# A change to a kernel

A Trainium2 kernel in Tile. Each change is traced through the code before it is run; then its result is given, and at the end why.

## The inputs

From the reference program:

~~~python
D_MODEL = 1024
BATCH = 1
SEQ = 256
DEPTH = 1
RET_HEADS = 8
RET_QK_DIM = 64
RET_V_DIM = 128
RET_CHUNK = 128
ROPE_BASE = 10000.0
MOBA_HEADS = 8
MOBA_HEAD_DIM = 64
MOBA_BLOCK = 256
MOBA_TOPK = 3
MOBA_Q_CHUNK = 32
REL_BUCKETS = 32
REL_MAX_DIST = 2048
PEER_HEADS = 8
PEER_N_KEYS = 128
PEER_N_EXPERTS = PEER_N_KEYS * PEER_N_KEYS
PEER_QUERY_DIM = 256
PEER_TOPK = 16
PEER_TOKEN_CHUNK = 128
NORM_EPS = 1e-6
NEG_INF = -1e30
RET_QK_W = RET_HEADS * RET_QK_DIM
RET_V_W = RET_HEADS * RET_V_DIM
MOBA_W = MOBA_HEADS * MOBA_HEAD_DIM
IN_SIZES = (RET_QK_W, RET_QK_W, RET_V_W, RET_V_W, MOBA_W, MOBA_W, MOBA_W, D_MODEL, D_MODEL)
IN_WIDTH = sum(IN_SIZES)
kernel_name = "hybrid_retention_moba_peer_layer"
_drawn_inputs = setup_inputs
def setup_inputs(seed: int = 0) -> dict:
    key = jax.random.key(seed)
    ks = jax.random.split(key, 14)
    f32 = jnp.float32
    nrm = lambda k, shape, scale: jax.random.normal(k, shape, f32) * scale
    return {
        "x": nrm(ks[0], (BATCH, SEQ, D_MODEL), 1.0),
        "mix_norm_g": 1.0 + nrm(ks[1], (DEPTH, D_MODEL), 0.1),
        "w_in": nrm(ks[2], (DEPTH, D_MODEL, IN_WIDTH), D_MODEL ** -0.5),
        "ret_w_branch": nrm(ks[3], (DEPTH, RET_V_W, D_MODEL), RET_V_W ** -0.5),
        "moba_q_gain": 1.0 + nrm(ks[4], (DEPTH, MOBA_HEAD_DIM), 0.1),
        "moba_k_gain": 1.0 + nrm(ks[5], (DEPTH, MOBA_HEAD_DIM), 0.1),
        "moba_w_branch": nrm(ks[6], (DEPTH, MOBA_W, D_MODEL), MOBA_W ** -0.5),
        "rel_bias": nrm(ks[7], (REL_BUCKETS, MOBA_HEADS), 0.5),
        "w_out": nrm(ks[8], (DEPTH, D_MODEL, D_MODEL), D_MODEL ** -0.5),
        "ffn_norm_g": 1.0 + nrm(ks[9], (DEPTH, D_MODEL), 0.1),
        "peer_w_q": nrm(ks[10], (DEPTH, D_MODEL, PEER_HEADS * PEER_QUERY_DIM), D_MODEL ** -0.5),
        "peer_sub_keys": nrm(ks[11], (DEPTH, PEER_HEADS, 2, PEER_N_KEYS, PEER_QUERY_DIM // 2), (PEER_QUERY_DIM // 2) ** -0.5),
        "peer_u": nrm(ks[12], (DEPTH, PEER_N_EXPERTS, D_MODEL), D_MODEL ** -0.5),
        "peer_v": nrm(ks[13], (DEPTH, PEER_N_EXPERTS, D_MODEL), D_MODEL ** -0.5),
    }
def setup_inputs(seed=0):
    import zlib
    import numpy as np
    out = dict(_drawn_inputs(seed))
    spreads = {}
    factors = {'moba_q_gain': 6.11,
     'moba_k_gain': 5.314,
     'ffn_norm_g': 8.0,
     'peer_w_q': 3.923,
     'peer_sub_keys': 3.931,
     'peer_u': 4.33,
     'peer_v': 3.913}
    for name, (base, spread) in spreads.items():
        noise = np.random.default_rng([zlib.crc32(name.encode()), seed]).standard_normal(out[name].shape)
        drawn = base * np.exp(spread * noise) if base else spread * noise
        out[name] = __import__('jax').numpy.asarray(drawn.astype(out[name].dtype))
    for name, factor in factors.items():
        out[name] = (out[name] * factor).astype(out[name].dtype)
    return out
~~~

## The kernel

This version passes the check below. Parts that the changes do not touch are left out, as marked.

~~~python
import math
from contextlib import ExitStack
from functools import partial
import numpy as np
import concourse.bass as bass
import concourse.tile as tile
from concourse import mybir
from concourse._compat import with_exitstack
F32 = mybir.dt.float32
F32R = mybir.dt.float32r
BF16 = mybir.dt.bfloat16
F16 = mybir.dt.float16
I16 = mybir.dt.int16
I32 = mybir.dt.int32
U32 = mybir.dt.uint32
AF = mybir.ActivationFunctionType
OP = mybir.AluOpType
AX = mybir.AxisListType
P = 128
S = 256
NT = S // P
D = 1024
KC = D // P
H = 8
NK = 128
NE = NK * NK
NG = 64
NXP = 16
NXG = 4
NXV = 1
NX = NXP * NXG
NA = S - NG - NX
ND = S - NG - NXP * NXV
RING = 6
GATHER_V = 0.65
GATHER = 1.04
GATHER_G = 1.14
RAWS = 6
AHEAD = 4
TAHEAD = 2
BUDGET_Q = 1.7
BUDGET = 1.5
GSTEP = 1.92
LAG_G = 2
SCRATCH = 88
TOPK = 16
HELD = [0, 1, 2, 8, 14, 21] + list(range(26, 62, 6)) + [61, 66]
HELD0 = 2
FOLD = 48
NPRE = 18
STEP = 7
PRE0 = 14
PERIOD = 3
TURN = ()
WARM = 8
GROW = 96
SK = 16
NP = H * TOPK
NJ = NP // 2
NU = NJ + NX
NV = NJ + NXP * NXV
PLAIN = [6 + 10 * i for i in range(6)]
EPS = 1e-6
NEG = -1e30
LOWEST = -3.4e38
CAND = [(0, 1, TOPK), (1, 1, 8), (2, 2, 5), (4, 4, 3), (8, 8, 1)]
COFF = np.concatenate([[0], np.cumsum([a * b for _, a, b in CAND])]).tolist()
NCAND = COFF[-1]
@with_exitstack
def layer_kernel(ctx, tc, x, mix_norm_g, w_in, ret_w_branch, moba_q_gain, moba_k_gain, moba_w_branch,
                 rel_bias, w_out, ffn_norm_g, peer_w_q, peer_sub_keys, peer_u, peer_v,
                 c_rope, c_decay, c_col, c_bucket, out, dbg=None):
    nc = tc.nc
    V, A, G, T = nc.vector, nc.scalar, nc.gpsimd, nc.tensor
    ctx.enter_context(tc.manual_schedule())
    cp = ctx.enter_context(tc.tile_pool(name="cp", bufs=1))
    rg = ctx.enter_context(tc.tile_pool(name="rg", bufs=1))
    hp_ = ctx.enter_context(tc.tile_pool(name="hp", bufs=1))
    psum = ctx.enter_context(tc.tile_pool(name="ps", bufs=1, space=bass.MemoryType.PSUM))
    dr = ctx.enter_context(tc.tile_pool(name="dr", bufs=1, space=bass.MemoryType.DRAM))
    def dump(name, t):
        if dbg is not None and name in dbg:
            nc.sync.dma_start(dbg[name], t)
    def acc(i):
        return psum.tile([P, 512], F32, name="acc", tag=f"acc{i}", bufs=2)
    def side():
        return psum.tile([P, 512], F32, name="side", bufs=4)
    raw_ring = rg.tile([P, RAWS, 1024], F32, name="raw_ring")
    raw_count = [0]
    def raw_tile(n=1):
        i = raw_count[0] % RAWS
        raw_count[0] += n
        assert i + n <= RAWS
        return raw_ring[:, i] if n == 1 else raw_ring[:, i:i + n]
    def hi_tile(dt=F32R):
        return rg.tile([P, 1024], dt, name="rhi_", tag="rhi", bufs=4)
    def lo_tile(dt=F32R):
        return rg.tile([P, 1024], dt, name="rlo_", tag="rlo", bufs=4)
    x_flat = x.rearrange("b s d -> (b s) d")
    out_flat = out.rearrange("b s d -> (b s) d")
    def row(src):
        return bass.AP(tensor=src.tensor, offset=src.offset, ap=[[0, P], [1, D]])
    tasks = []
    def add(gen, front=False):
        tasks.insert(0, gen) if front else tasks.append(gen)
    def advance(g):
        try:
            next(g)
            return True
        except StopIteration:
            tasks.remove(g)
            return False
    def pump(n=3):
        for g in list(tasks)[:n]:
            if g in tasks:
                advance(g)
    def finish(g):
        while g in tasks:
            advance(g)
    def split_to(hi, lo, src, engine=V):
        A.activation(hi, src, AF.Copy)
        engine.tensor_tensor(lo, src, hi.bitcast(F32), op=OP.subtract)
    def rsqrt_(pool, a, shape, name):
        y = pool.tile(shape, F32, name=name + "y", bufs=2)
        m = minus_half if len(shape) == 2 else minus_half.rearrange("p (a b) -> p a b", a=shape[1])
        G.tensor_tensor(y, a, m[:, :shape[1]], op=OP.pow)
        return y
    xt = cp.tile([P, NT, D], F32, name="xt", tag="b8")
    nc.sync.dma_start(xt[:, 0, :512], x_flat[:P, :512])
    nc.scalar.dma_start(xt[:, 0, 512:], x_flat[:P, 512:])
    h2 = cp.tile([P, D], F32, name="h2", tag="h2")
    r2 = cp.tile([P, NT], F32, name="r2")
    x1d = dr.tile([P, NT, D], F32, name="x1d")
    h2x = dr.tile([NX, D], F32, name="h2x")
    h2y = dr.tile([NXG, H, NXP, D], F32, name="h2y")
    eix = dr.tile([NXG, H, NXP, TOPK], I32, name="eix")
    gx = [dr.tile([NXG, H, NXP, TOPK], F32, name=f"gx{i}") for i in range(2)]
    hTf = cp.tile([P, KC, NA], F32, name="hTf", tag="hTf")
    hh = [hp_.tile([P, 4, S], F32R, name="hh", bufs=2) for _ in range(2)]
    hl = [hp_.tile([P, 4, S], F32R, name="hl", bufs=2) for _ in range(2)]
    turned = dr.tile([NPRE, P, D], F32, name="turned")
    ident = cp.tile([P, P], F32, name="ident")
    iota = cp.tile([P, P], F32, name="iota")
    minus_half = cp.tile([P, NT * H], F32, name="minus_half")
    c1 = ExitStack()
    ap = c1.enter_context(tc.tile_pool(name="ap", bufs=1, side="right"))
    wk = c1.enter_context(tc.tile_pool(name="wk", bufs=1, side="right"))
    def t4(shape, name, dt=F32):
        return wk.tile(shape, dt, name=name, tag="t4", bufs=3)
    def t2(shape, name):
        return wk.tile(shape, F32, name=name, tag="t2", bufs=4)
    pieces = []
    def unit(src, kc, n0, lhs, mode, epilogue, before=None):
        u = {"lhs": lhs, "kc": kc, "mode": mode, "epi": epilogue, "before": before, "o": None}
        for k0 in range(0, kc, 2):
            pieces.append((u, src, k0, n0))
    raws, splits = {}, {}
    def load(i):
        if i < len(pieces):
            u, src, k0, n0 = pieces[i]
            raws[i] = raw_tile()
            nc.sync.dma_start(raws[i].rearrange("p (k n) -> p k n", k=2),
                              src[k0 * P:(k0 + 2) * P, n0:n0 + 512].rearrange("(k p) n -> p k n", p=P))
    def cut(i, engine=V):
        if i < len(pieces):
            hi, lo = hi_tile(), lo_tile()
            split_to(hi, lo, raws.pop(i), engine)
            splits[i] = (hi, lo)
    def products(i):
        u, src, k0, n0 = pieces[i]
        hi, lo = splits.pop(i)
        kc = u["kc"]
        if k0 == 0:
            if u["before"]:
                u["before"]()
            u["o"] = [acc(i) for i in range(2)]
        o = u["o"]
        lh, ll = u["lhs"]
        def parts(j):
            k, n = k0 + j, slice(j * 512, (j + 1) * 512)
            return k, lh[k // 4][:, k % 4, :], ll[k // 4][:, k % 4, :], hi[:, n], lo[:, n]
        if u["mode"] == "nat":
            for t in range(NT):
                s = slice(t * P, (t + 1) * P)
                for j in range(2):
                    k, xh, xl, wh, wl = parts(j)
                    T.matmul(o[t], xh[:, s], wh, start=(k == 0), stop=False)
                    T.matmul(o[t], xh[:, s], wl, start=False, stop=False)
                    T.matmul(o[t], xl[:, s], wh, start=False, stop=(k == kc - 1))
        else:
            for j in range(2):
                k, xh, xl, wh, wl = parts(j)
                for b in range(4):
                    s = slice(b * P, (b + 1) * P)
                    d = o[b // 2][:, (b % 2) * S:(b % 2 + 1) * S]
                    T.matmul(d, wh[:, s], xh, start=(k == 0 and b % 2 == 0), stop=False, skip_group_check=True)
                    T.matmul(d, wh[:, s], xl, start=False, stop=False, skip_group_check=True)
                    T.matmul(d, wl[:, s], xh, start=False, stop=(k == kc - 1), skip_group_check=True)
        if k0 + 2 == kc:
            g = u["epi"](o)
            add(g, front=True)
            advance(g)
    jp = wk.tile([P, P], I32, name="jp")
    warm = wk.tile([P, 1], F32, name="warm")
    gain1 = ap.tile([P, D], F32, name="gain1", tag="b4a")
    ones = wk.tile([P, P], F32, name="ones")
    nc.scalar.dma_start(gain1[GROW:GROW + 1], mix_norm_g)
    nc.sync.dma_start(xt[:, 1, :], x_flat[P:, :])
    early = ([ap.tile([P, D], F32, name="eraw"), h2],
             [ap.tile([P, D], F32, name="eT"), hTf.rearrange("p k t -> p (k t)")[:, :D]])
    rb = ap.tile([33, H], F32, name="rb")
    rbl = ap.tile([32, H], F32, name="rbl")
    bk = t2([33, 384], "bk")
    bias = ap.tile([P, H, S], F32, name="bias", tag="b8d")
    skew = dr.tile([SK, H, 384], F32, name="skew")
    rope = ap.tile([P, NT, 2, 64], F32, name="rope")
    col = ap.tile([P, 2, H], F32, name="col")
    gain = ap.tile([P, 2], F32, name="gain")
    decay = ap.tile([P, H, P], F32, name="decay", tag="b4b")
    grow2 = ap.tile([P, D], F32, name="grow2")
    ss1 = wk.tile([P, NT], F32, name="ss1")
    ss2 = ap.tile([P, 2, NT], F32, name="ss2")
    def transposed(src, dst, t, scale=1.0):
        p = side()
        for c in range(4):
            T.transpose(p[:, c * P:(c + 1) * P], src[:, c * P:(c + 1) * P], ident)
        A.activation(dst[:, :, t * P:(t + 1) * P], p.rearrange("p (c q) -> p c q", c=4), AF.Copy, scale=scale)
    mqk = [ap.tile([P, 4, S], F32, name=f"mqk{i}", tag="b4" + "de"[i]) for i in range(2)]
    mv = ap.tile([P, NT, 512], F32, name="mv", tag="b4a")
    rqk = [ap.tile([P, 4, S], F32, name=f"rqk{i}", tag="b4" + "fg"[i]) for i in range(2)]
    rqdT = ap.tile([P, 4, P], F32, name="rqdT")
    kdec = ap.tile([P, 512], F32, name="kdec")
    rv = [ap.tile([P, D], F32, name=f"rv{i}", tag="b4" + "hi"[i]) for i in range(2)]
    kv = ap.tile([P, 4, S], F32, name="kv", tag="b4c")
    ret = ap.tile([P, NT, D], F32, name="ret")
    ah = [ap.tile([P, 4, S], F32R, name="ah")]
    al = [ap.tile([P, 4, S], F32R, name="al")]
    def qk_norm(which):
        def epi(o):
            ss = wk.tile([P, NT, H], F32, name="qkss", bufs=2)
# ... lines 241 to 260 left out
    def rotary(which):
        def epi(o):
# ... lines 263 to 277 left out
            x_ = 1 - which
            dst = kdec if which else t2([P, 512], "rqd")
            G.tensor_tensor(dst.rearrange("p (h d) -> p h d", h=H), rs[x_].rearrange("p (h d) -> p h d", h=H),
                            col[:, x_, :, None].to_broadcast([P, H, 64]), op=OP.mult)
# ... lines 282 to 284 left out
            for t in range(NT):
                transposed(rs[t], rqk[which], t)
                yield
            if not which:
                transposed(dst, rqdT, 0)
                yield
        return epi
    def copy_out(dst, j):
        def epi(o):
            for t in range(NT):
                A.activation(dst[t][:, 512 * j:512 * (j + 1)], o[t], AF.Copy)
            yield
        return epi
    def attention():
        ssum = wk.tile([P, NT, H], F32, name="ssum")
        for t in range(NT):
            w = (t + 1) * P
            pr = wk.tile([P, H, S], F32, name="pr")
# ... lines 303 to 315 left out
            sm = wk.tile([P, H], F32, name="smx")
# ... lines 317 to 321 left out
            rs = wk.tile([P, H], F32, name="rs")
# ... lines 323 to 325 left out
            for kt in range(t + 1):
# ... lines 327 to 334 left out
                for i in range(H):
                    h = 2 * (i % 4) + i // 4
                    T.matmul(po[:, h * 64:(h + 1) * 64], prT[:, i, :], mv[:, kt, h * 64:(h + 1) * 64],
                             start=(kt == 0 and i == 0), stop=(kt == t), skip_group_check=True)
            at = t2([P, 512], "at")
            for c in range(2):
# ... lines 341 to 351 left out
    def mv_epi(o):
        for t in range(NT):
            A.activation(mv[:, t, :], o[t], AF.Copy)
        add(att)
        yield
    def retention():
# ... lines 358 to 365 left out
        for t in range(NT):
# ... lines 367 to 377 left out
            st6 = wk.tile([P, H, 6], F32, name="st6")
            mvv = wk.tile([P, H, 2], F32, name="mvv")
            va = wk.tile([P, H], F32, name="va")
            nm = wk.tile([P, H], F32, name="nm")
            os_ = [side() for _ in range(2)]
            for c in range(2):
                for j in range(4):
                    h = 2 * j + c
                    T.matmul(os_[c][:, j * P:(j + 1) * P], st[:, 4 * c + j, :], rv[t][:, h * P:(h + 1) * P],
                             start=(j == 0), stop=(t == 0), skip_group_check=True)
            for j in range(4 if t else 0):
                for c in range(2):
                    b = slice(c * 64, (c + 1) * 64)
# ... lines 391 to 408 left out
    def rv_epi(o):
        for t in range(NT):
            A.activation(rv[t][:, 512:1024], o[t], AF.Copy)
        add(rtn)
        yield
    def gated():
        for t in range(NT):
            for q in range(2):
                p = side()
                for c in range(4):
                    k = 4 * q + c
                    T.transpose(p[:, c * P:(c + 1) * P], ret[:, t, k * P:(k + 1) * P], ident)
                split_to(rh[q][:, :, t * P:(t + 1) * P], rl[q][:, :, t * P:(t + 1) * P],
                         p.rearrange("p (c q) -> p c q", c=4))
                yield
# ... lines 424 to 440 left out
    def by_token(a):
        return a[:, :4, :].rearrange("p k t -> p (k t)").rearrange("p (t n) -> p t n", t=NT)
    def merge_gate(dst, j):
        def epi(o):
            if j == 0:
                for t in range(NT):
                    A.activation(by_token(dst)[:, t], o[t], AF.Sigmoid)
                return
            for b in range(2):
                k = 4 * j + 2 * b
                A.activation(dst[:, k:k + 2, :], o[b].rearrange("p (a t) -> p a t", a=2), AF.Sigmoid)
            yield
        return epi
    def branch_b(j):
        def epi(o):
            if j == 0:
                for t in range(NT):
                    V.tensor_tensor(by_token(sb)[:, t], by_token(sb)[:, t], o[t], op=OP.mult)
                return
            for b in range(2):
                k = 4 * j + 2 * b
                V.tensor_tensor(sb[:, k:k + 2, :], sb[:, k:k + 2, :], o[b].rearrange("p (a t) -> p a t", a=2),
                                op=OP.mult)
            yield
        return epi
# ... lines 466 to 486 left out
                split_to(mh[j][:, 2 * b:2 * b + 2, :], ml[j][:, 2 * b:2 * b + 2, :], m)
            yield
        return epi
    hTd_parts = []
    def residual(j):
        def epi(o):
            xg = []
            for t in range(NT):
                c = slice(512 * j, 512 * (j + 1))
                V.tensor_tensor(xt[:, t, c], xt[:, t, c], o[t], op=OP.add)
            for t in range(NT):
                c = slice(512 * j, 512 * (j + 1))
                a = t2([P, 512], "xg")
                V.tensor_tensor(a, xt[:, t, c], grow2[:, c], op=OP.mult)
                sq = t2([P, 512], "sq2")
                A.activation(sq, xt[:, t, c], AF.Square, accum_out=ss2[:, j, t:t + 1])
                xg.append(a)
            yield
            yield
            for t in range(NT):
                p = side()
                for c in range(4):
                    T.transpose(p[:, c * P:(c + 1) * P], xg[t][:, c * P:(c + 1) * P], ident)
                split_to(qk_h[j][:, :, t * P:(t + 1) * P], qk_l[j][:, :, t * P:(t + 1) * P],
                         p.rearrange("p (c q) -> p c q", c=4))
            if j == 0:
                return
            nc.gpsimd.dma_start(x1d, xt)
            V.tensor_tensor(ss2[:, 0], ss2[:, 0], ss2[:, 1], op=OP.add)
            V.tensor_scalar(ss2[:, 0], ss2[:, 0], 1.0 / D, EPS, op0=OP.mult, op1=OP.add)
            G.tensor_tensor(r2, ss2[:, 0], minus_half[:, :NT], op=OP.pow)
            yield
            V.scalar_tensor_tensor(h2, xt[:, 0, :], r2[:, 0:1], grow2, op0=OP.mult, op1=OP.mult)
            hn = t4([P, D], "hn2")
            V.scalar_tensor_tensor(hn, xt[:, 1, :], r2[:, 1:2], grow2, op0=OP.mult, op1=OP.mult)
            yield
            hp = t4([P, D], "hp")
            A.activation(hp.rearrange("p (k g i) -> p g k i", k=KC, g=4), hn.rearrange("p (g k i) -> p g k i", k=KC, g=4),
                         AF.Copy)
            for src, t0, n0, n in ((h2, NG, P, NA - P), (hn, 0, 0, P)):
                for q in range(2 if n else 0):
                    k = slice(4 * q, 4 * q + 4)
                    p = side()
                    for c in range(4):
                        T.transpose(p[:, c * P:(c + 1) * P], src.rearrange("p (i k) -> p k i", k=KC)[:, 4 * q + c], ident)
                    pv = p.rearrange("p (c q) -> p c q", c=4)[:, :, t0:t0 + n]
                    A.activation(hTf[:, k, n0:n0 + n], pv, AF.Copy)
                yield
            for q in range(2):
                p = side()
                for c in range(4):
                    T.transpose(p[:, c * P:(c + 1) * P], hp[:, (4 * q + c) * P:(4 * q + c + 1) * P], ident)
                hTd_parts.append(p)
            yield
            nc.gpsimd.dma_start(h2x, h2[P - NX:])
            nc.gpsimd.dma_start(h2[NG:], h2[:NG])
            yield
            for n in range(NXG):
                src = h2x[NXP * ((n - NXV) % NXG):][:NXP]
                nc.gpsimd.dma_start(h2y[n].rearrange("h i d -> i h d"), src[:, None, :].to_broadcast([NXP, H, D]))
                yield
        return epi
    def queries(q):
        def epi(o):
            qT = scratch[:, 4096:5120].rearrange("p (j t) -> p j t", j=4)
            for b in range(2):
                A.activation(qT[:, 2 * b:2 * b + 2, :], o[b].rearrange("p (a t) -> p a t", a=2), AF.Copy)
            yield
            if q == 0:
                yield
                yield
                assert sk_task not in tasks
            if q == 3:
                for c in range(TAHEAD):
                    transpose_u(c)
            for t in range(NT):
                p = side()
                for j in range(4):
                    T.matmul(p[:, j * P:(j + 1) * P], qT[:, j, t * P:(t + 1) * P], skT[:, 4 * q + j, :],
                             start=True, stop=True)
                n0 = 512 * (2 * q + t)
                s_sb = scratch[:, n0:n0 + 512].rearrange("p (j i) -> p j i", j=4)
                A.activation(s_sb, p.rearrange("p (j i) -> p j i", j=4), AF.Copy, scale=r2[:, t:t + 1])
                (chain if t == 0 else topk_rest).append(topk(t, q, s_sb))
            yield
        return epi
    att, rtn, gtd = attention(), retention(), gated()
    w0 = w_in[0]
    hx = (hh, hl)
    unit(w0, KC, 3072, hx, "nat", qk_norm(0))
    unit(w0, KC, 3584, hx, "nat", qk_norm(1))
    unit(w0, KC, 4096, hx, "nat", mv_epi)
    unit(w0, KC, 0, hx, "nat", rotary(0))
    unit(w0, KC, 512, hx, "nat", rotary(1))
    unit(w0, KC, 1024, hx, "nat", copy_out(rv, 0))
    unit(w0, KC, 1536, hx, "nat", rv_epi)
    sa = ap.tile([P, KC, S], F32, name="sa")
    sb = ap.tile([P, KC, S], F32, name="sb", tag="b8d")
    unit(w0, KC, 4608, hx, "nat", merge_gate(sa, 0))
    unit(w0, KC, 5120, hx, "T", merge_gate(sa, 1))
    unit(w0, KC, 5632, hx, "nat", merge_gate(sb, 0), before=lambda: finish(att))
    unit(w0, KC, 2048, hx, "nat", swish(0))
    unit(w0, KC, 2560, hx, "nat", swish(1))
    unit(w0, KC, 6144, hx, "T", merge_gate(sb, 1))
    rh = [ap.tile([P, 4, S], F32R, name=f"rh{i}", tag="b4" + "de"[i]) for i in range(2)]
    rl = [ap.tile([P, 4, S], F32R, name=f"rl{i}", tag="b4" + "fg"[i]) for i in range(2)]
    unit(moba_w_branch[0], 4, 0, (ah, al), "nat", branch_b(0))
    unit(moba_w_branch[0], 4, 512, (ah, al), "T", branch_b(1), before=lambda: finish(gtd))
    mh = [ap.tile([P, 4, S], F32R, name=f"mh{i}", tag="b4" + "hi"[i]) for i in range(2)]
    ml = [ap.tile([P, 4, S], F32R, name=f"ml{i}", tag="b4" + "ca"[i]) for i in range(2)]
    unit(ret_w_branch[0], KC, 0, (rh, rl), "nat", branch_a(0))
    unit(ret_w_branch[0], KC, 512, (rh, rl), "T", branch_a(1))
    unit(w_out[0], KC, 0, (mh, ml), "nat", residual(0))
    unit(w_out[0], KC, 512, (mh, ml), "nat", residual(1))
    n_mixer = len(pieces)
    qk_h = [hp_.tile([P, 4, S], F32R, name="hh", bufs=2) for _ in range(2)]
    qk_l = [hp_.tile([P, 4, S], F32R, name="hl", bufs=2) for _ in range(2)]
    for q in range(4):
        unit(peer_w_q[0], KC, 512 * q, (qk_h, qk_l), "T", queries(q))
    def load_rows(tab, c):
        r = raw_tile()
        nc.sync.dma_start(r, tab[0, c * P:(c + 1) * P, :])
        return r
    u_raw, u_T, v_raw, v_cut, w_cut = {}, {}, {}, {}, {}
    sk_at = n_mixer + 5
    def load_any(i):
        if sk_at <= i < sk_at + 2:
            r = raw_tile().rearrange("p (j i) -> p j i", j=H)
            nc.sync.dma_start(r, peer_sub_keys[0].rearrange("h c n d -> n (h c) d")[:, H * (i - sk_at):H * (i - sk_at + 1), :])
            sk_raw.append(r)
            return
        i -= 2 * (i >= sk_at)
        if i < len(pieces):
            load(i)
        elif i < len(pieces) + NK:
            c = i - len(pieces)
            if c in HELD:
                return
            if early_chunk(c):
                u_raw[c] = raw_tile()
                nc.sync.dma_start(u_raw[c], turned[c // STEP])
            elif c in TURN:
                u_raw[c] = raw_tile()
                load_quarters(nc.sync, u_raw[c], c)
            else:
                u_raw[c] = load_rows(peer_u, c)
        elif i < len(pieces) + 2 * NK:
            v_raw[i - len(pieces) - NK] = load_rows(peer_v, i - len(pieces) - NK)
    state = {"loaded": 3}
    sk_raw = []
    def load_to(i):
        while state["loaded"] < i + AHEAD + 2 * (i + AHEAD > sk_at):
            load_any(state["loaded"])
            state["loaded"] += 1
    def transpose_u(c):
        if c < NK and early_chunk(c):
            u_T[c] = u_raw.pop(c)
        elif c in TURN:
            r = u_raw.pop(c)
            u_T[c] = hi_tile(F32)
            for k in range(0, KC, 4):
                turn(u_T[c], r, slice(k, k + 4))
        elif c < NK:
            r = u_raw.pop(c)
            u_T[c] = hi_tile(F32)
            for q in range(2):
                p = side()
                for k in range(4):
                    T.transpose(p[:, k * P:(k + 1) * P], r.rearrange("p (i k) -> p k i", k=KC)[:, 4 * q + k], ident)
                A.activation(u_T[c][:, 512 * q:512 * (q + 1)], p, AF.Copy)
    def early_chunk(c):
        return c % STEP == STEP - 1 and c // STEP < NPRE
    def load_quarters(queue, dst, c):
        src = peer_u[0, c * P:(c + 1) * P, :].rearrange("(b a) (g d) -> g a b d", a=32, g=4)
        for g in range(4):
            queue.dma_start(dst[32 * g:32 * g + 32].rearrange("a (b d) -> a b d", b=4), src[g])
    def turn(dst, src, k):
        V.transpose(dst.rearrange("p (k b a) -> p b k a", k=KC, b=4)[:, :, k],
                    src.rearrange("p (b k i) -> p b k i", b=4, k=KC)[:, :, k])
    def early_turns(i):
        m, step = divmod(i - PRE0, PERIOD)
        if step == 0 and -1 <= m < NPRE - 1:
            load_quarters(nc.scalar, early[0][(m + 1) % 2], STEP * (m + 1) + STEP - 1)
        if 0 <= m < NPRE:
            if step < 2:
                turn(early[1][m % 2], early[0][m % 2], slice(4 * step, 4 * step + 4))
            if step == PERIOD - 1:
                nc.scalar.dma_start(turned[m], early[1][m % 2])
    G.iota(jp, pattern=[[1, P]], base=0, channel_multiplier=-1)
    G.memset(minus_half, -0.5)
    V.memset(ones, 1.0)
    A.activation(warm, minus_half[:, 0:1], AF.Square)
    V.tensor_scalar(ident, jp, 0.0, None, op0=OP.is_equal)
    V.memset(gain1[:GROW], 0.0)
    G.iota(iota, pattern=[[1, P]], base=0, channel_multiplier=0, allow_small_or_imprecise_dtypes=True)
    for i in range(3):
        load(i)
    nc.sync.dma_start(rbl, rel_bias)
    nc.sync.dma_start(bk, c_bucket)
    busy = side()
    for i in range(WARM):
        T.matmul(busy[:, i % 4 * P:(i % 4 + 1) * P], ident, ident, start=True, stop=True)
    grow1 = [acc(i) for i in range(2)]
    for q in range(2):
        T.matmul(grow1[q], ones[:GROW + 1], gain1[:GROW + 1, 512 * q:512 * (q + 1)], start=True, stop=True)
    hn1 = [t4([P, D], "hn") for _ in range(NT)]
    for t in range(NT):
        A.activation(hn1[t], xt[:, t, :], AF.Square, accum_out=ss1[:, t:t + 1])
    sides = []
    def factor(t):
        V.tensor_scalar(ss1[:, t:t + 1], ss1[:, t:t + 1], 1.0 / D, EPS, op0=OP.mult, op1=OP.add)
        return rsqrt_(wk, ss1[:, t:t + 1], [P, 1], "n")
    factors1 = [factor(0)]
    for t in range(NT):
        for q in range(2):
            c = slice(512 * q, 512 * (q + 1))
            V.scalar_tensor_tensor(hn1[t][:, c], xt[:, t, c], factors1[t], grow1[q], op0=OP.mult, op1=OP.mult)
            if not sides:
                factors1.append(factor(1))
            p = side()
            for k in range(4 * q, 4 * q + 4):
                T.transpose(p[:, (k % 4) * P:(k % 4 + 1) * P], hn1[t][:, k * P:(k + 1) * P], ident)
            sides.append(p.rearrange("p (c q) -> p c q", c=4))
    cut(0, G)
    for q in range(2):
        for t in range(NT):
            n = slice(t * P, (t + 1) * P)
            A.activation(hh[q][:, :, n], sides[2 * t + q], AF.Copy)
    for q in range(2):
        for t in range(NT):
            n = slice(t * P, (t + 1) * P)
            V.tensor_tensor(hl[q][:, :, n], sides[2 * t + q], hh[q][:, :, n].bitcast(F32), op=OP.subtract)
        cut(1 + q)
    def biases():
        V.memset(rb[32:33, :], NEG)
        V.tensor_copy(rb[0:32, :].rearrange("b (c i) -> b c i", c=2), rbl.rearrange("b (i c) -> b c i", c=2))
        yield
        yield
        p = side()
        T.matmul(p[:H, :384], rb, bk, start=True, stop=True)
        rr = wk.tile([H, 384], F32, name="rr")
        V.tensor_copy(rr, p[:H, :384])
        G.dma_start(skew.rearrange("p h j -> h p j"), rr[:, None, :].to_broadcast([H, SK, 384]))
        yield
        V.tensor_scalar(gain[:, 0:1], gain[:, 0:1], 0.125, None, op0=OP.mult)
        for _ in range(5):
            yield
        s_ = skew[:, :, :]
        for i in range(0, P, SK):
            G.dma_start(bias[i:i + SK], bass.AP(tensor=s_.tensor, offset=s_.offset + P - 1 - i,
                                                ap=[[H * 384 - 1, SK], [384, H], [1, S]]))
        yield
    nc.sync.dma_start(rope, c_rope.rearrange("(t p) a b -> p t a b", p=P))
    G.dma_start(col, c_col)
    for s in range(2):
        G.dma_start(gain[s * 64:(s + 1) * 64, 0:1], moba_q_gain.rearrange("a b -> b a"))
        G.dma_start(gain[s * 64:(s + 1) * 64, 1:2], moba_k_gain.rearrange("a b -> b a"))
    add(biases())
    for i in range(n_mixer + 3):
        load_to(i + 1)
        if i == 8:
            nc.sync.dma_start(decay, c_decay)
        if i == 12:
            nc.sync.dma_start(grow2, row(ffn_norm_g))
        cut(i + 3)
        products(i)
        early_turns(i)
        pump()
    while tasks:
        pump()
    dump("x1", xt)
    c1.close()
    wp = ctx.enter_context(tc.tile_pool(name="wp", bufs=1, side="right"))
    W = wp.tile([P, NK, ND], F32, name="W")
    scratch = W[:, SCRATCH:, :].rearrange("p c t -> p (c t)")
    tk = ctx.enter_context(tc.tile_pool(name="tk", bufs=1))
    ei = tk.tile([P, NT, NP], I32, name="ei")
    av = tk.tile([P, NJ + NX], F32, name="av")
    eg = tk.tile([P, NJ + NX], I32, name="eg")
    gg = tk.tile([P, NJ + NX], F32, name="gg")
    gates = tk.tile([P, NT, NP], F32, name="gates")
    i12f = tk.tile([P, NT, 2, NP], F32, name="i12f")
    oh_more = tk.tile([P, 2, 2, NK, 4], F16, name="oh_more")
    iota4 = tk.tile([P, NK, 4], F16, name="iota4")
    tI = tk.tile([P, NT, 2, P], F16, name="tI")
    tS = tk.tile([P, NT, P], F32, name="tS")
    tM = tk.tile([P, NT, 2, P], F16, name="tM")
    hTd = tk.tile([P, KC, NA], F32, name="hTd", tag="hx")
    for q in range(2):
        A.activation(hTd[:, 4 * q:4 * q + 4], hTd_parts[q].rearrange("p (c t) -> p c t", c=4), AF.Copy)
    skT = cp.tile([P, 2 * H, NK], F32, name="skT", tag="b8")
    def sub_keys():
        for q in range(4):
            p = side()
            for j in range(4):
                T.transpose(p[:, j * P:(j + 1) * P], sk_raw[q // 2][:, q % 2 * 4 + j, :], ident)
            A.activation(skT[:, 4 * q:4 * q + 4, :], p.rearrange("p (j i) -> p j i", j=4), AF.Copy)
            if q == 1:
                yield
    sk_task = sub_keys()
    add(sk_task)
    def top16(lanes):
        for vals, idx, src, tmp in lanes:
            V.max(vals[:, 0:8], src)
        for vals, idx, src, tmp in lanes:
            V.max_index(idx[:, 0:8], vals[:, 0:8], src)
        yield
        for vals, idx, src, tmp in lanes:
            V.match_replace(tmp, vals[:, 0:8], src, LOWEST)
        for vals, idx, src, tmp in lanes:
            V.max(vals[:, 8:16], tmp)
        for vals, idx, src, tmp in lanes:
            V.max_index(idx[:, 8:16], vals[:, 8:16], tmp)
    gs = {"n": 0, "u": 0, "dot": 0, "v": 0, "sum": 0, "rows": {}, "x": 0, "soft": False, "xdone": False, "later": [], "pace": GATHER}
    topk_rest = []
    ready = []
    v_order = [*range(NJ, NV), *range(NJ)]
    pick = tk.tile([P, 32], F32, name="pick")
    def x_rows(a, n):
        t0 = NG + (n - NXV) % NXG * NXP
        return a[t0:t0 + NXP, 0, :].rearrange("i (h k) -> i h k", k=TOPK)
    def topk(t, q, s_sb):
        v = tk.tile([P, 2, 2, TOPK], F32, name="tv", bufs=2)
        xi = tk.tile([P, 2, 2, TOPK], U32, name="tx", bufs=2)
        tmp = [scratch[:, 6144 + 128 * j:6272 + 128 * j] for j in range(2)]
        for i in range(2):
            for _ in top16([(v[:, j, i, :], xi[:, j, i, :], s_sb[:, 2 * i + j, :], tmp[j]) for j in range(2)]):
                yield 0.85
            yield 1.25
        xf = tk.tile([P, 2, 2, TOPK], F32, name="txf", bufs=2)
        V.tensor_copy(xf, xi)
        V.tensor_scalar(xf[:, 0], xf[:, 0], float(NK), None, op0=OP.mult)
        cand = []
        for n0, src in ((6400, v), (6528, xf)):
            dst = scratch[:, n0:n0 + 2 * NCAND].rearrange("p (h n) -> p h n", h=2)
            if src is xf:
                dst = tk.tile([P, 2, NCAND], I16, name="ce", bufs=2)
            for (i, a, b), n in zip(CAND, COFF):
                V.tensor_tensor(dst[:, :, n:n + a * b].rearrange("p h (a b) -> p h a b", a=a),
                                src[:, 1, :, None, :b].to_broadcast([P, 2, a, b]),
                                src[:, 0, :, i:i + a, None].to_broadcast([P, 2, a, b]), op=OP.add)
            cand.append(dst)
            yield 0.5
        cs, ce = cand
        ts_ = tk.tile([P, 2, TOPK], F32, name="ts_")
        ti = tk.tile([P, 2, TOPK], U32, name="ti")
        tf = tk.tile([P, 2, TOPK], F32, name="tf")
        ef = tk.tile([P, 2, TOPK], I16, name="ef")
        for _ in top16([(ts_[:, h, :], ti[:, h, :], cs[:, h, :], tmp[h][:, :NCAND]) for h in range(2)]):
            yield 0.55
        V.tensor_copy(tf, ti)
        yield 0.85
        for h in range(2):
            oh = scratch[:, 5120:5120 + TOPK * NCAND // 2].bitcast(I16).rearrange("p (k n) -> p k n", k=TOPK)
            V.tensor_tensor(oh, iota[:, None, :NCAND].to_broadcast([P, TOPK, NCAND]),
                            tf[:, h, :, None].to_broadcast([P, TOPK, NCAND]), op=OP.is_equal)
            yield 0.9
            V.tensor_tensor(oh, oh, ce[:, h, None, :].to_broadcast([P, TOPK, NCAND]), op=OP.mult)
            with nc.allow_low_precision("one term of each sum is not zero, an integer below 2 ** 14"):
                V.tensor_reduce(ef[:, h, :], oh, axis=AX.X, op=OP.add)
            yield 1.9
        sl = slice(2 * q * TOPK, 2 * (q + 1) * TOPK)
        e1 = ef.rearrange("p h k -> p (h k)")
        V.tensor_copy(ei[:, t, sl], e1)
        if t == 0:
            sg = slice(q * TOPK, (q + 1) * TOPK)
            lo_, up_ = slice(sl.start, sl.start + TOPK), slice(sl.start + TOPK, sl.stop)
# ... lines 854 to 860 left out
        i1i = tk.tile([P, 2 * TOPK], I32, name="i1i")
# ... lines 862 to 864 left out
        V.tensor_tensor(gates[:, t, sl].rearrange("p (h k) -> p h k", h=2), ts_,
                        ts_[:, :, 0:1].to_broadcast([P, 2, TOPK]), op=OP.subtract)
        if q == 3 and t == 0:
            after(2, partial(exponentials, 0))
            after(5, soften)
        yield 1.0
        if q == 3 and t:
            gs["pace"] = GATHER_G
            yield 2.0
# ... lines 874 to 877 left out
    def exponentials(t):
        A.activation(gates[:, t], gates[:, t], AF.Exp)
    def normalize(t):
        g = gates[:, t].rearrange("p (h k) -> p h k", h=H)
        sm = tk.tile([P, H], F32, name="sm")
        V.tensor_reduce(sm, g, axis=AX.X, op=OP.add)
        V.reciprocal(sm, sm)
        V.tensor_tensor(g, g, sm[:, :, None].to_broadcast([P, H, TOPK]), op=OP.mult)
        return g
    def soften():
        g = normalize(0)
        for a, b in ((gg[:NG, :NJ], 0), (gg[NG:, :NJ], 1)):
            dst = a.rearrange("p (q k) -> p q k", k=TOPK)
            src = g[:NG].rearrange("p (q b) k -> p q b k", b=2)[:, :, b]
            nc.gpsimd.dma_start(dst, src)
        for n in range(NXG):
            nc.gpsimd.dma_start(gx[0][n].rearrange("h i k -> i h k"), x_rows(gates, n))
        after(4, gates_x)
    chain = []
    def side_chain():
        while chain:
            g = chain.pop(0)
            yield from g
    credit = {"chain": 0.0, "gather": 0.0}
    def chain_step(us):
        credit["chain"] = min(credit["chain"], 0.0) + us
        while chain and credit["chain"] > 0:
            try:
                credit["chain"] -= next(chain[0])
            except StopIteration:
                chain.pop(0)
    def fetch(tab, j):
        n = gs["n"] % RING
        gs["n"] += 1
        r = tk.tile([P, D], F32, name="rows_", bufs=2) if n >= 4 else hp_.tile([P, D], F32, name="rows", tag=("hl", "hh")[n % 2], bufs=2)
        G.indirect_dma_start(out=r, out_offset=None, in_=tab,
                             in_offset=bass.IndirectOffsetOnAxis(ap=eg[:, j:j + 1], axis=0))
        gs["rows"][j] = r
    def gather(n):
        credit["gather"] += n
        while credit["gather"] >= 1:
            credit["gather"] -= 1
            gather_step()
    def dot_v(j, r, h):
        V.scalar_tensor_tensor(r, r, 1.0, h, op0=OP.mult, op1=OP.mult, accum_out=av[:, j:j + 1])
        gs["x"] += j >= NJ
# ... lines 924 to 927 left out
        def product():
            V.tensor_tensor(av[:, c], av[:, c], gg[:, c], op=OP.mult)
            nc.gpsimd.dma_start(gx[1].rearrange("n h i k -> (h i) n k"), av[:, c].rearrange("p (n k) -> p n k", n=NXG))
            after(2, back)
        def back():
            for n in range(NXV, NXG):
                nc.gpsimd.dma_start(x_rows(gates, n), gx[1][n].rearrange("h i k -> i h k"))
            gs["xdone"] = True
        after(2, product)
    def experts_x():
        nc.gpsimd.dma_start(eg[:, NJ:].rearrange("p (n k) -> p n k", n=NXG), eix.rearrange("n h i k -> (h i) n k"))
        def listed():
            ready[gs["u"]:gs["u"]] = range(NJ, NU)
        after(3, listed)
    def gates_x():
        nc.gpsimd.dma_start(gg[:, NJ:].rearrange("p (n k) -> p n k", n=NXG), gx[0].rearrange("n h i k -> (h i) n k"))
        gs["soft"] = True
    def after(n, f):
        gs["later"].append((n, f))
    def later():
        now, gs["later"] = gs["later"], []
        for n, f in now:
            f() if n <= 1 else after(n - 1, f)
    def gather_step():
        later()
        if gs["x"] == NX and gs["soft"]:
            weights_x()
        if gs["dot"] < NU:
            if gs["u"] < len(ready):
                fetch(peer_u[0], ready[gs["u"]])
                gs["u"] += 1
            elif gs["u"] == NU and NU - gs["dot"] + gs["v"] < RING:
                fetch(peer_v[0], v_order[gs["v"]])
                gs["v"] += 1
            if gs["dot"] < gs["u"] and (gs["u"] - gs["dot"] == RING - 1 or gs["u"] == NU):
                j = ready[gs["dot"]]
                r = gs["rows"].pop(j)
                h = h2 if j < NJ else h2r[(j - NJ) // TOPK]
                after(1, partial(dot_v, j, r, h))
                gs["dot"] += 1
# ... lines 968 to 975 left out
        if gs["sum"] < gs["v"] and (gs["v"] - gs["sum"] == RING or gs["v"] == NV):
            j = v_order[gs["sum"]]
            r = gs["rows"].pop(j)
            if j in (0, NJ):
                a = cp.tile([P, D], F32, name="vacc", tag="h2") if j == 0 else tk.tile([P, D], F32, name="accx", tag="hx")
                gs["acc" if j == 0 else "accx"] = a
                A.activation(a, r, AF.Copy, scale=av[:, j:j + 1])
            else:
                a = gs["acc" if j < NJ else "accx"]
                V.scalar_tensor_tensor(a, r, av[:, j:j + 1], a, op0=OP.mult, op1=OP.add)
            gs["sum"] += 1
# ... lines 987 to 990 left out
    def hold():
        n0, c = 1024 * (len(HELD) - len(held)), held.pop(0)
        u_raw[c] = W[:, HELD0:SCRATCH, :].rearrange("p c t -> p (c t)")[:, n0:n0 + D]
        nc.sync.dma_start(u_raw[c], peer_u[0, c * P:(c + 1) * P, :])
    for i in range(n_mixer + 3, len(pieces)):
        load_to(i + 1)
        if held and i > n_mixer + 4:
            hold()
        products(i)
# ... lines 1000 to 1008 left out
    def one_hots(oh_buf, t, k, n):
        hot = oh_more[:, n % 2]
        o2 = oh_buf[:, n % 3].rearrange("p (w i a) -> p w i a", w=2, a=4)
        o1 = oh_buf[:, 3, 512 * (n % 2):512 * (n % 2 + 1)].bitcast(BF16).rearrange("p (a i) -> p a i", a=4)
        shape = [P, 2, NK, 4]
        V.tensor_tensor(hot, iota4[:, None].to_broadcast(shape), tI[:, t, :, None, k:k + 4].to_broadcast(shape), op=OP.is_equal)
        V.tensor_tensor(o2, hot[:, 1:2].to_broadcast(shape), tM[:, t, :, None, k:k + 4].to_broadcast(shape), op=OP.mult)
        def factors():
            for j in range(4):
                A.activation(o1[:, j], hot[:, 0, :, j], AF.Copy, scale=tS[:, t, k + j:k + j + 1])
        return [(o2[:, 0, :, j], o2[:, 1, :, j], o1[:, j]) for j in range(4)], factors
    full = []
    def gates_finish():
        while full:
            gates_evac(*full.pop())
    def dense_gates():
        def columns(t):
# ... lines 1026 to 1028 left out
            g = tk.tile([P, 2, NA], F32, name="gl", bufs=2)
            s = slice(0, P) if t else slice(NG, NG + ND - NA)
            A.activation(tI[:, t, :, s], p[:, :2 * P].rearrange("p (j i) -> p j i", j=2)[:, :, s], AF.Copy)
            A.activation(g[:, 0, s], p[:, 2 * P:3 * P][:, s], AF.Copy)
            def parts():
                a, b, e = g[:, 0, s], g[:, 1, s], tS[:, t, s]
                V.tensor_scalar(e.bitcast(I32), a.bitcast(I32), 0x7F800000, None, op0=OP.bitwise_and)
                V.tensor_scalar(e, e, 2.0 ** -100, 2.0 ** -10, op0=OP.max, op1=OP.mult)
                V.tensor_scalar(b.bitcast(I32), e.bitcast(I32), -1.0, float(0x7F000000), op0=OP.mult, op1=OP.add)
                V.tensor_tensor(b, a, b, op=OP.mult)
                V.tensor_copy(tM[:, t, 0, s], b)
                V.tensor_tensor(tM[:, t, 1, s], b, tM[:, t, 0, s], op=OP.subtract)
            return parts
        oh_buf = cp.tile([P, 4, D], F16, name="oh_buf", tag="b8")
# ... lines 1043 to 1047 left out
        for n0 in range(0, ND + 4 * LAG_G, 4):
            gates_finish()
            if n0 == P - 8:
                while not gs["xdone"]:
                    gather_step()
                parts = columns(0)
            elif n0 == P - 4:
                parts()
            if len(built) == LAG_G or (n0 >= ND and built):
                n1, oh = built.pop(0)
                p = acc(1)
# ... lines 1059 to 1064 left out
            if n0 < ND:
                t, k0 = (1, n0) if n0 < P else (0, n0 - P + NG)
                built.append((n0, one_hots(oh_buf, t, k0, n0 // 4)))
            yield GSTEP
    def gates_evac(n0, p):
        w = W[:, :, n0:n0 + 4]
        c = tok["chunks"] if n0 < NA else 0
        if c < NK:
            A.activation(w[:, c:], p[:, c:], AF.Copy)
        if c:
            V.tensor_tensor(w[:, :c], p[:, :c], w[:, :c], op=OP.mult)
        tok["done"] = min(n0 + 4, NA)
    topk_all = list(chain)
    chain.append(dense_gates())
    def product_evac(c, p):
        n = tok["done"]
        w = W[:, c:c + 2, :]
        g = tk.tile([P, 2, NA], F32, name="gl", bufs=2)
        src = p[:, :2 * NA].rearrange("p (c t) -> p c t", c=2)
        tok["chunks"] = c + 2
        if n:
            A.activation(g[:, :, :n], src[:, :, :n], AF.Gelu)
            G.tensor_tensor(w[:, :, :n], w[:, :, :n], g[:, :, :n], op=OP.mult)
        if n < NA:
            A.activation(w[:, :, n:NA], src[:, :, n:], AF.Gelu)
    def cut_v(c):
        if c < NK:
            hi, lo = hi_tile(), lo_tile()
            split_to(hi, lo, v_raw.pop(c))
            v_cut[c] = (hi, lo)
    def cut_w(c):
        if c < NK:
            w = cw[:, c // 2 % 2]
            A.activation(w[:, :, :ND], W[:, c:c + 2, :], AF.Copy)
            V.tensor_tensor(w[:, :, ND:], W[:, c:c + 2, :], w[:, :, :ND].bitcast(F32), op=OP.subtract)
            w_cut[c] = w
    h2r = []
    def rows_x(n):
        if n < NXG:
            h2r.append(lo_tile(F32))
            nc.scalar.dma_start(h2r[n], h2y[n].rearrange("h i d -> (h i) d"))
    for c in range(NK):
# ... lines 1107 to 1109 left out
        transpose_u(c + TAHEAD)
        if c and c % 2 == 0:
            product_evac(c - 2, pa)
        if c == SCRATCH:
# ... lines 1114 to 1117 left out
        uT = u_T.pop(c)
        hT = hTd if c in TURN or early_chunk(c) else hTf
        for k in range(KC):
            n = c % 2 * NA
            T.matmul(pa[:, n:n + NA], uT[:, k * P:(k + 1) * P], hT[:, k], start=(c % 2 == 0 and k == 0),
                     stop=(k == KC - 1), skip_group_check=True)
        pump()
        if c < NK - 6 or gs["dot"] == NU and gs["v"] - gs["sum"] < RING - 1:
            gather(gs["pace"])
        chain_step(BUDGET)
        if c == NK - 4:
# ... lines 1129 to 1131 left out
            cw = cp.tile([P, 2, D], F32R, name="cw", tag="b8")[:, :, :4 * ND].rearrange("p s (c t) -> p s c t", c=2)
# ... lines 1133 to 1142 left out
    def block(b, c):
        vh, vl, w = cuts[c]
        n = slice(b * P, (b + 1) * P)
        if vl is None:
            T.matmul(o[b][:, :ND], vh[:, n], w, start=False, stop=False, skip_group_check=True)
            return
        T.matmul(o[b][:, :2 * ND], vh[:, n], w, start=(c == 0), stop=False, skip_group_check=True)
        T.matmul(o[b][:, :ND], vl[:, n], w[:, :ND], start=False, stop=(c == NK - 1), skip_group_check=True)
    cuts = {}
    for c in range(NK):
        load_to(len(pieces) + NK + c + 2)
        if (c + 2) // 2 not in PLAIN:
            cut_v(c + 2)
            if c % 2 == 0:
                cut_w(c + 2)
        if c // 2 in PLAIN:
            cuts[c] = (v_raw.pop(c), None, W[:, c, :])
        else:
            cuts[c] = (*v_cut.pop(c), w_cut[c - c % 2][:, c % 2])
        if c < NK - 2:
# ... lines 1163 to 1166 left out
        if c == FOLD:
# ... lines 1168 to 1172 left out
            rx = cp.tile([P, 2, P], F32, name="rx", tag="hTf")
# ... lines 1174 to 1176 left out
        if c == NK - 5:
            while gs["sum"] < NV:
                gather_step()
            r0 = tk.tile([P, D], F32, name="rows_", bufs=2)
            nc.gpsimd.dma_start(r0[:NG], x1d[:NG, 0, :])
            upper = hp_.tile([P, D], F32, name="rows", tag="hh", bufs=2)
            r1 = hp_.tile([P, D], F32, name="rows", tag="hh", bufs=2)
# ... lines 1184 to 1193 left out
    def add_up(b):
        t = back[b] = hp_.tile([P, 512], F32, name="turned", tag="hl", bufs=2)
        A.activation(t[:, :ND], o[b][:, ND:2 * ND], AF.Copy)
        V.tensor_tensor(t[:, :ND], t[:, :ND], o[b][:, :ND], op=OP.add)
    def turn_back(b):
# ... lines 1199 to 1210 left out
        if b in (3, 5, 7):
            d = slice({3: 0, 5: 512, 7: 768}[b], P * (b + 1))
            nc.sync.dma_start(out_flat[P:, d], r1[:, d])
            q = nc.scalar if b == 7 else nc.sync
            q.dma_start(out_flat[NG:P - NXP, d], r0b[:half, d])
    for b in range(KC):
# ... lines 1217 to 1245 left out
_INS = ["x", "mix_norm_g", "w_in", "ret_w_branch", "moba_q_gain", "moba_k_gain", "moba_w_branch", "rel_bias",
        "w_out", "ffn_norm_g", "peer_w_q", "peer_sub_keys", "peer_u", "peer_v"]
_TABLES = ["c_rope", "c_decay", "c_col", "c_bucket"]
_OUTS = [((1, 256, 1024), "float32")]
def kernel(**inputs):
# ... lines 1251 to 1256 left out
    for name in _INS + _TABLES:
        a = np.ascontiguousarray(tables[name] if name in tables else inputs[name])
        arrays[f"in_{name}_dram"] = a
        args.append(nc.dram_tensor(f"in_{name}_dram", a.shape, mybir.dt.from_np(a.dtype), kind="ExternalInput").ap())
    for i, (shape, dtype) in enumerate(_OUTS):
        dt = mybir.dt.from_np(np.dtype(dtype))
        args.append(nc.dram_tensor(f"out_{i}_dram", shape, dt, kind="ExternalOutput").ap())
# ... lines 1264 to 1268 left out
~~~

## The check

Each version is built for the chip and then run in the instruction-level simulator with its race detector on. The run must end, and the outputs must be finite and agree with the reference within bounds. A version can fail by a data race, a semaphore race, a deadlock, NaN or inf, wrong values, a read of memory that it has not written, or a refusal by the build. The simulator fills memory that was never written with NaN and refuses most reads of bytes that still belong to an earlier tile. Tile gives a tile its slot at its first write; tiles of one tag take their slots in the order in which the code first writes them, while other ready work may be reordered; a deadlock over slots is found when the kernel is built.

## Change 1, to the kernel above

~~~diff
--- before.py
+++ after.py
@@ -47,10 +47,9 @@
 HELD = [0, 1, 2, 8, 14, 21] + list(range(26, 62, 6)) + [61, 66]
 HELD0 = 2
 FOLD = 48
-NPRE = 18
-STEP = 7
-PRE0 = 14
-PERIOD = 3
+NPRE = 21
+STEP = 6
+STARTS = [14, 17, 20, 23, 26, 29, 32, 34, 36, 38, 40, 42, 45, 48, 51, 54, 57, 60, 63, 66, 69]
 TURN = ()
 WARM = 8
 GROW = 96
@@ -664,13 +663,15 @@
         V.transpose(dst.rearrange("p (k b a) -> p b k a", k=KC, b=4)[:, :, k],
                     src.rearrange("p (b k i) -> p b k i", b=4, k=KC)[:, :, k])
     def early_turns(i):
-        m, step = divmod(i - PRE0, PERIOD)
-        if step == 0 and -1 <= m < NPRE - 1:
-            load_quarters(nc.scalar, early[0][(m + 1) % 2], STEP * (m + 1) + STEP - 1)
-        if 0 <= m < NPRE:
-            if step < 2:
+        begun = [STARTS[0] - 3] + STARTS
+        if i in begun[:NPRE]:
+            m = begun.index(i)
+            load_quarters(nc.scalar, early[0][m % 2], STEP * m + STEP - 1)
+        for m in range(NPRE):
+            step = i - STARTS[m]
+            if step in (0, 1):
                 turn(early[1][m % 2], early[0][m % 2], slice(4 * step, 4 * step + 4))
-            if step == PERIOD - 1:
+            if step == (1 if i + 1 in STARTS else 2) and not (step == 2 and i in STARTS):
                 nc.scalar.dma_start(turned[m], early[1][m % 2])
     G.iota(jp, pattern=[[1, P]], base=0, channel_multiplier=-1)
     G.memset(minus_half, -0.5)
~~~

### Trace

1. The diff, hunk by hunk.
 - Constants: `NPRE` goes 18 to 21 and `STEP` 7 to 6. `PRE0` and `PERIOD` give way to the list `STARTS` of 21 entries. This resizes the DRAM tile `turned` ([NPRE, P, D]) and changes which chunks `early_chunk(c)` selects.
 - `early_turns(i)`: new loop-index rules for the quarter loads into `early[0][m % 2]`, for the two `turn` calls into `early[1][m % 2]`, and for the store to `turned[m]` on the scalar queue. The buffers are `eraw`/`h2`, `eT`/the front of `hTf`, and `turned`.

2. Sizes and range. The mixer units: 13 units with kc = 8 give 4 pieces each, 52; two `moba_w_branch` units with kc = 4 give 4 together, 56; two `ret_w_branch` units give 8, 64; two `w_out` units give 8, 72. So `n_mixer` = 72 and `for i in range(n_mixer + 3)` runs i = 0..74. The last start is 69, so its steps 0, 1, 2 fall at 69, 70, 71, inside the loop. `len(STARTS)` = 21: 14 17 20 23 26 29 32 34 36 38 40 42 45 48 51 54 57 60 63 66 69. It agrees with `NPRE`. `turned` grows from 9 MiB to 10.5 MiB of DRAM; nothing grows in SBUF.

3. Does `early_chunk` collide with `HELD` or run past 128? The chunks are 5, 11, ..., 6*20 + 5 = 125. The `HELD` residues mod 6 are: 0, 1, 2, 2, 2, 3 for 0, 1, 2, 8, 14, 21; 2 for 26..56; 1 for 61; 0 for 66. None is 5. The last early chunk under the old constants was 7*17 + 6 = 125, the same as now, so the last read of `hTd` (tag "hx", shared with `accx`) stays at the same chunk. Closed.

4. Loads. `begun` = [11] + STARTS, and `begun[:21]` ends at 66. Load 0 is at i = 11 into `eraw`, load 1 at i = 14 into `h2`, load 2 at i = 17 into `eraw`. Turn 0 reads `eraw` at 14 and 15, before load 2 at 17. In the tight stretch load 8 is at i = 34 into `eraw` and turn 6 read `eraw` at 32 and 33. Load 20 is at 66, turn 18 at 63 and 64. Each chunk number is `STEP * m + STEP - 1` = 5, 11, ..., 125, matching `c // STEP` = m in `load_any`. The trace order of write and read is right everywhere, and Tile derives the waits from it.

5. Turns. `step in (0, 1)` gives slices 0:4 and 4:8 of k, the whole of KC = 8. `early[1][m % 2]` is filled at S and S + 1 for each m. Operands are as before: fp32, SBUF to SBUF, on the Vector engine.

6. Do `h2` and `hTf` get their final contents only after their staging use? The last odd m is 19, turned at 66 and 67. `residual(1)` is the unit of pieces 68..71, so its epilogue starts at i = 71 and writes `h2` some yields later. m = 20 uses `eraw` and `eT`, which live until `c1.close()` after the loop. Closed by these indices.

7. Stores: `if step == (1 if i + 1 in STARTS else 2) and not (step == 2 and i in STARTS)`. Is each m stored exactly once? By hand:
 - m = 0, start 14. At i = 15 step is 1; i + 1 = 16 is not in STARTS, so 2 is wanted: false. At i = 16 step is 2; i + 1 = 17 is in STARTS, so 1 is wanted: false. At i = 17 step is 3: false. No store.
 - m = 1, start 17. i = 18: 19 not in the list, 2 wanted, step 1: false. i = 19: 20 is in the list, 1 wanted, step 2: false. No store.
 - m = 6, start 32. i = 33: 34 is in the list, 1 wanted, step 1; the second clause holds: stored.
 - m = 10, start 40. i = 41: 42 is in the list: stored.
 - m = 11, start 42. i = 43: 44 is not in the list, 2 wanted: false. i = 44: 45 is in the list, 1 wanted, step 2: false. No store.
 - m = 19, start 66. i = 67: 68 not in the list: false. i = 68: 69 in the list: false. No store.
 - m = 20, start 69. i = 71: 72 not in the list, 2 wanted, step 2, and 71 not in STARTS: stored.
 So a gap of two gives a store and a gap of three gives none. Stored: m = 6..10 and 20. Missing: m = 0..5 and 11..19, fifteen slices of `turned`.

8. Does anything else write those slices? The only printed writer is `nc.scalar.dma_start(turned[m], early[1][m % 2])`. The omitted pieces that touch the chunk loop work on `turned` nowhere visible; in `add_up`, `name="turned"` is only a tile name in pool `hp`, another tile altogether.

9. Who reads them? `load_any`: `if early_chunk(c): u_raw[c] = raw_tile(); nc.sync.dma_start(u_raw[c], turned[c // STEP])`. For c = 5, 5 % 6 = 5 and 5 // 6 = 0, so it reads `turned[0]`, which nothing wrote. The load index is 88 + 2 + 5 = 95, reached soon after the peer queries. The next are c = 11 (`turned[1]`) and so on up to 35, then 71 to 119. `HELD` does not skip any of them.

10. What follows from that read? `transpose_u(5)` does `u_T[c] = u_raw.pop(c)`, and the matmul with `hTd` takes it straight as the stationary operand, so NaN from the filled memory would, if the load itself were let through, spread into `pa`, the Gelu and W, and then the output. The NaN is a consequence of the read of unwritten DRAM, which comes first. The DRAM tile itself is partly written (m = 6..10 and 20), and the build has no evident cause to stop.

11. Remaining place: the raw ring. An early chunk holds its `raw_ring` slot until its matmul as before; each non-held chunk takes one slot in either branch, so slot rotation does not depend on `STEP`. `rhi` is used by fewer chunks. Nothing there.

12. Weighing. Loads, turns, chunk numbering and staging lifetimes hold. The store condition fails for every chunk whose successor starts three iterations later, on every schedule. The forecast is a read of never-written memory at the load of chunk 5 from `turned[0]`; the NaN it carries onward would be the second way to describe the same fault.

Verdict before the run: it reads memory that it has not written, or goes out of bounds (chance of passing: 2 in 100).

### Result

The version produced NaN or inf.

~~~text
NonfiniteError: turned_88 has 131072 nan elements, 100%
~~~

## Trying a fix

Step 7 found this fault: the store test looks at `i + 1`, which moves with i, instead of at `STARTS[m] + 2`. The message names `turned_88` with 131072 NaN elements, 100%; that is 128 * 1024, one [P, D] slice, which fits the unwritten `turned[0]` of step 9.

~~~diff
--- before.py
+++ after.py
@@ -672,5 +672,5 @@
             if step in (0, 1):
                 turn(early[1][m % 2], early[0][m % 2], slice(4 * step, 4 * step + 4))
-            if step == (1 if i + 1 in STARTS else 2) and not (step == 2 and i in STARTS):
+            if step == (1 if STARTS[m] + 2 in STARTS else 2):
                 nc.scalar.dma_start(turned[m], early[1][m % 2])
     G.iota(jp, pattern=[[1, P]], base=0, channel_multiplier=-1)
~~~

Starts 32 to 40 lie two before their successors and store at step 1, after the second turn; the other sixteen store at step 2, the last at i = 71. All 21 slices are written once, before any load of them. No tile grows. The remaining risk is a fault hidden behind the NaN, such as the raw ring with an early chunk every six, whose loads partly rest on left-out lines; it looks small. Chance of passing: 88 in 100.

The patched version passed the check.

The run confirms that the patched version passes the whole check; it was not run on a chip. The patch cures the fault: one store per slice, after the second `turn`, with no added ordering. It gives up no part of the change and no overlap, and the printed code shows no second place to mend. The constants and the load and turn rules were tested only together with it.

## Why change 1 failed

The check decides the case: DRAM that nothing wrote is filled with NaN. Before the change `divmod(i - PRE0, PERIOD)` gave every m the steps 0, 1 and 2 exactly once, so `step == PERIOD - 1` stored each slice once.

By the code, a chip would be harmed too (not run): the matmuls of fifteen chunks would take whatever DRAM held as their expert rows.

The trace in hindsight. The cause was reached, but the forecast outcome was not the one reported: the stop was reported as NaN in the data of `turned`, not as a read of unwritten memory. Step 7 decided it; its hand evaluation recounts correctly, as do the 72 pieces of step 2 and load index 95 of step 9.

Step 10 holds in that the NaN is a consequence of the read of unwritten DRAM, which comes first; the report named the NaN in the tile's data, not in anything it would have spread to. The forecast in step 12 rests on the same reading. The build did accept the partly written tile, as step 10 expected. Step 8 could not see the left-out lines for another writer; the all-NaN slice supports its answer. The patched version changed only the store condition and passed, which agrees with the trace closing the loads, turns and staging lifetimes.

To carry over. When a fixed period is replaced by a list of starts with uneven gaps, evaluate the store condition by hand for each distinct gap and for the last entry, and see that each slice that is later read is stored at least once, after its last turn and before the next turn into the same buffer. Under this check, an unwritten DRAM slice may be reported as NaN in the data.
